# A change to a kernel

A Trainium2 kernel in Tile. Each change is traced through the code before it is run; then its result is given, and at the end why.

## The inputs

From the reference program:

~~~python
D_MODEL = 2048
BATCH = 1
SEQ = 256
DEPTH = 2
N_MEM = 256
W_MEM = D_MODEL // 4
W_CONV = (D_MODEL - W_MEM) // 2
W_DIFF = D_MODEL - W_MEM - W_CONV
W_MIX = W_CONV + W_DIFF + W_MEM
CONV_GROUP_DIM = 128
CONV_GROUPS = W_CONV // CONV_GROUP_DIM
CONV_WIDTH = 3
DIFF_V_DIM = 128
DIFF_HALF_DIM = 64
DIFF_HEADS = W_DIFF // DIFF_V_DIM
MEM_HEAD_DIM = 128
MEM_HEADS = W_MEM // MEM_HEAD_DIM
Q_BLOCK = 128
EPS = 1e-6
SPLIT_SIZES = (W_CONV, W_CONV, W_CONV, W_CONV,
               W_DIFF, W_DIFF, W_DIFF, W_DIFF,
               W_MEM, W_MEM)
IN_COLS = sum(SPLIT_SIZES)
DEPTH_2 = 1
HEAD_DIM_A = 64
HQ_A = 16
HKV_A = 4
GQA_GROUP = HQ_A // HKV_A
WINDOW = 128
ROPE_THETA = 10000.0
H_B = 4
DK_B = D_MODEL // 2 // H_B
DV_B = D_MODEL // H_B
GK_RANK = 16
GK_NORMALIZER = 16.0
CHUNK = 64
D_FF = ((8 * D_MODEL // 3 + 255) // 256) * 256
Q_A = HQ_A * HEAD_DIM_A
KV_A = HKV_A * HEAD_DIM_A
QK_B = H_B * DK_B
V_B = H_B * DV_B
IN_COLS_2 = sum(SPLIT_SIZES_2)
def setup_inputs(seed=0):
    out = dict(first_inputs(seed))
    for name, value in second_inputs(seed + 1).items():
        if name != "x":
            out[name + "_2"] = value
    return out
def setup_inputs(seed=0):
    import zlib
    import numpy as np
    out = dict(_drawn_inputs(seed))
    spreads = {}
    factors = {'conv_b': 5.091,
     'diff_q_norm_g': 6.739,
     'diff_k_norm_g': 6.667,
     'lambda_q1': 4.217,
     'lambda_q2': 2.691,
     'lambda_k2': 3.854,
     'diff_head_norm_g': 7.338,
     'mem_norm_g': 8.0,
     'mem_q_norm_g': 8.0,
     'mem_k_norm_g': 8.0,
     'mix_norm_pre_2': 6.053,
     'mix_norm_post_2': 44.014,
     'attn_sinks_2': 64.0,
     'b_gk_2': 5.108,
     'gla_norm_2': 42.31,
     'ffn_norm_pre_2': 36.432,
     'ffn_norm_post_2': 53.999,
     'conv_b_2': 36.984}
    for name, (base, spread) in spreads.items():
        noise = np.random.default_rng([zlib.crc32(name.encode()), seed]).standard_normal(out[name].shape)
        drawn = base * np.exp(spread * noise) if base else spread * noise
        out[name] = jnp.asarray(drawn.astype(out[name].dtype))
    for name, factor in factors.items():
        out[name] = (out[name] * factor).astype(out[name].dtype)
    return out
~~~

## The kernel

This version passes the check below. Parts that the changes do not touch are left out, as marked.

~~~python
from collections import deque
import concourse.bass as bass
import concourse.tile as tile
from concourse import mybir
F32 = mybir.dt.float32
F32R = mybir.dt.float32r
I32 = mybir.dt.int32
U32 = mybir.dt.uint32
AF = mybir.ActivationFunctionType
ALU = mybir.AluOpType
AX = mybir.AxisListType
P = 128
D = 2048
EPS = 1e-6
NEG = -1.0e30
TWO_PI = 6.283185307179586
PI_F = 3.1415925
C_ID, C_ONE, C_INV, C_SWA, C_SCAN, C_GLA, C_SUM, C_DIST, C_END = 0, 128, 256, 288, 672, 928, 1056, 1184, 1696
R_NORMG, R_MEMG, R_C, R_MIXPRE, R_FFNPRE, R_BGK, R_GLA = (0, 16), (32, 48), 64, 80, 96, 112, 120
R_POS, R_CW, R_CB, R_HG, R_MQ, R_MK, R_DQ, R_DK, R_MIXPOST, R_FFNPOST = (
    128, 130, 166, 178, 180, 182, 184, 186, 188, 204)
R_BMOD, R_CW2, R_CB2 = 256, 352, 616
DFF = 5632
NFF = DFF // P
N2 = 11792
def host_constants(np):
# ... lines 27 to 42 left out
    c[:, C_DIST:C_DIST + 512] = dd.reshape(P, 512)
# ... lines 44 to 52 left out
def lay_pieces(np, name, w):
    layers, rows, n = w.shape
    out, c0 = np.empty((layers, rows * n), w.dtype), 0
    for width in cuts(name, n):
        src = w[:, :, c0:c0 + width].reshape(layers, -1, row_tiles(width), P, width).transpose(0, 1, 3, 2, 4)
# ... lines 58 to 61 left out
class Weight:
# ... lines 63 to 67 left out
    def piece(self, k0, kt, c0, n):
        assert self.chunks[c0] == n and kt == row_tiles(n) and k0 % kt == 0
        at = self.rows * c0 + k0 * P * n
        return self.ap[at:at + kt * P * n].rearrange("(p k n) -> p k n", p=P, k=kt)
class Slots:
# ... lines 73 to 79 left out
    def get(self, shape=None, dtype=F32):
        i = self.free.popleft()
        self.uid += 1
        t = self.pool.tile(shape or [P, self.cols], dtype, tag=f"{self.tag}{i}", name=f"{self.tag}{i}_{self.uid}")
        self.owner[id(t)] = (i, t)
        return t
    def put(self, *ts):
        for t in ts:
            i, _ = self.owner.pop(id(t))
            self.free.append(i)
# ... lines 90 to 101 left out
class Metered:
    def __init__(self, nc):
# ... lines 104 to 107 left out
        self.side = Meter(nc.tensor, self.spent, "p", 0.0, 0.00083)
class Item:
    def __init__(self, kind, fn, src=None, kt=0, n=0):
        self.kind, self.fn, self.src, self.kt, self.n = kind, fn, src, kt, n
        self.time = 0.00253 * kt * max(n, 64)
        self.place = None
class Kernel:
# ... lines 115 to 122 stand in the diff
        self.evac, self.held, self.urgent, self.bg = [], [], [], deque()
        self.credit = {"v": 0.0, "s": 0.0}
        self.uid = 0
        self.users = deque([None, None], 2)
        self.heavy = False
        self.st = {}
        self.written = set()
    def nm(self, s):
        self.uid += 1
        return f"{s}_{self.uid}"
    def weight(self, name, l=0, rows=D):
# ... lines 134 to 140 stand in the diff
        dens = [(self.HEAVY if self.items[i].heavy else 1.0) * self.items[i].time for i in idx]
        step, have = sum(dens) / n_mod, 0.0
        at = {}
        for i, d in zip(idx, dens):
            have += d
            while have >= step - 1e-9 and n_mod:
                at.setdefault(i, []).append(self.mod_queue.popleft())
                have -= step
                n_mod -= 1
        new = self.items[:first]
        for i in range(first, len(self.items)):
            new.extend(at.get(i, []))
            new.append(self.items[i])
        self.items = new
    def run(self):
        src = [it for it in self.items if it.src is not None]
        widx = [j for j, it in enumerate(src) if it.kind == "w"]
# ... lines 158 to 167 stand in the diff
                if it.place:
                    it.hi, it.lo = it.place()
# ... lines 170 to 177 stand in the diff
                load(j + self.RB)
        state["l"] = 0
        def load_to(n):
            while state["l"] < min(n, self.RB, len(src)):
                load(state["l"])
                state["l"] += 1
        def consume_to(n):
            while state["c"] < n:
                consume(state["c"])
                state["c"] += 1
        self.load_to, self.consume_to = load_to, consume_to
        wi = 0
        for it in self.items:
            if it.kind == "do":
                it.fn()
                continue
            load_to(self.RB)
            if it.kind == "mod":
                while state["c"] <= it.pos:
# ... lines 197 to 204 left out
            it.fn(it.hi, it.lo)
# ... lines 206 to 231 left out
        for _ in range(100000):
# ... lines 233 to 242 left out
    def pieces(self, w, c0, n, ks, kt, mm, done, at=()):
        for pi in range(0, len(ks), kt):
            src = w.piece(ks[pi], kt, c0, n)
# ... lines 246 to 258 left out
        while self.users[i] in self.held:
            self.tick(100.0, False)
        return self.psA.tile(shape, F32, tag="acc", name=self.nm("acc"))
    def gemm_as(self, w, c0, n, ks, xT, done, k_at=None, at=()):
        nc, st = self.nc, {}
        def mm(i, k, hi, lo, s, e):
# ... lines 265 to 267 left out
            kt = k_at(k) if k_at else k
# ... lines 269 to 275 left out
    def gemm_halves(self, w, c0, ks, xT, done, place=None):
# ... lines 277 to 285 left out
        def half(tb, i, e):
            xh, xl = xT()
            hi, lo = box["w"][i]
# ... lines 289 to 293 left out
        def last():
# ... lines 295 to 301 left out
    def gemm_ws(self, w, c0, n, ks, xT, done, kt=2, at=()):
        nc, st = self.nc, {}
# ... lines 304 to 316 left out
    def gemm_wsu(self, w, c0, n, xT, done, at=(), banks=False):
        nc, st = self.nc, {}
# ... lines 319 to 335 left out
    def rstd(self, out, ss, inv_n, n):
        self.nc.vector.tensor_scalar(out=out, in0=ss, scalar1=inv_n, scalar2=EPS, op0=ALU.mult, op1=ALU.add)
        self.nc.gpsimd.tensor_tensor(out=out, in0=out, in1=self.mhalf[:, :n], op=ALU.pow)
    def square_sum(self, src, out):
        self.nc.scalar.activation(out=self.junk[:, :src.free_size()], in_=src, func=AF.Square, accum_out=out)
# ... lines 341 to 344 left out
    def split_plain(self, hi, lo, src):
        self.nc.scalar.copy(hi, src)
        self.nc.vector.tensor_tensor(out=lo, in0=src, in1=hi.bitcast(F32), op=ALU.subtract)
    def transpose(self, out, in_):
        self.nc.side.transpose(out, in_, self.ident)
    def bank(self, *shape):
        t = self.ps.get([P, 512])
        return t
    def setup(self, ctx):
        nc, tc, a = self.nc, self.tc, self.a
        pool = lambda name, **k: ctx.enter_context(tc.tile_pool(name=name, bufs=1, **k))
        self.cp = pool("consts")
# ... lines 357 to 359 left out
        self.scr = {n: dp.tile(s, F32, tag=n, name=n) for n, s in (
            ("x1", [2 * P, D]), ("x2", [2 * P, D]), ("x3", [2 * P, D]), ("gp1", [D]), ("gp2", [D]))}
        self.psA = ctx.enter_context(tc.tile_pool(name="psA", bufs=2, space=bass.MemoryType.PSUM))
        psB = pool("psB", space=bass.MemoryType.PSUM)
        self.ps = Slots(psB, "pb", 4, 512)
        self.tm = Slots(self.ap, "tm", 4, 1024)
        self.sm = Slots(self.cp, "sm", 14, 16)
        self.t1 = Slots(self.ap, "t1k", 2, 256)
        cst = self.cp.tile([P, C_DIST], F32, tag="cst", name="cst")
        self.cst = cst
        self.ident = cst[:, C_ID:C_ID + P]
        self.ones = cst[:, C_ONE:C_ONE + P]
        self.junk = self.cp.tile([P, 512], mybir.dt.bfloat16, tag="junk", name="junk")
        self.mhalf = self.cp.tile([P, 16], F32, tag="mhalf", name="mhalf")
# ... lines 374 to 382 stand in the diff
        self.d2 = Slots(self.lp, "d2k", 2, 512)
        self.dist = self.lp.tile([P, 512], F32, tag="dist", name="dist")
    def params(self):
        nc, a = self.nc, self.a
        nc.sync.dma_start(out=self.cols[:, 64:], in_=a["cols"][:, 64:])
        pos = self.sm_tile("pos_i", [P, 2], I32)
        nc.sync.dma_start(out=pos, in_=a["pos_cols"])
        yield
        for _ in range(6):
            yield
        nc.vector.tensor_copy(self.col(R_POS, 2), pos)
        th = self.sm.get()
        nc.scalar.activation(out=th, in_=self.col(R_C, 16), func=AF.Tanh, scale=0.5)
        nc.vector.scalar_tensor_tensor(out=self.ca, in0=th, scalar=1.0, in1=self.col(R_C, 16), op0=ALU.add, op1=ALU.mult)
        nc.vector.tensor_scalar(out=self.ca, in0=self.ca, scalar1=0.5, scalar2=None, op0=ALU.mult)
        self.sm.put(th)
        yield
        for l in range(2):
            for j, (r, s) in enumerate(((R_DQ, 0.125), (R_MQ, P ** -0.5), (R_HG, 1.0 - self.lam_init(l)))):
                nc.vector.tensor_scalar(out=self.sg[:, 3 * l + j:3 * l + j + 1], in0=self.col(r + l), scalar1=s,
                                        scalar2=None, op0=ALU.mult)
        yield
        self.st["params"] = True
    def params_attn(self):
        nc, a = self.nc, self.a
        nc.sync.dma_start(out=self.dist, in_=a["consts"][:, C_DIST:C_DIST + 512])
        lv = self.e2.get([P, 2, 2, 2, 64])
# ... lines 410 to 412 left out
        for _ in range(5):
# ... lines 414 to 434 left out
        for tb in range(2):
# ... lines 436 to 457 left out
    def plan_mod(self):
# ... lines 459 to 461 left out
        for j in range(24):
            box = {}
            for k0 in range(0, 16, 2):
# ... lines 465 to 479 left out
                src = w.piece(k0, 2, j * 512, 512)
# ... lines 481 to 500 left out
        pt = self.bank()
# ... lines 502 to 510 left out
    def mod_row(self, gcol, postcol, dst):
# ... lines 512 to 514 left out
        for _ in range(3):
            yield
        pt = self.bank()
        self.transpose(pt[:16, :P], gp)
        row = self.t1.get([P, 256])
        nc.vector.tensor_copy(row[:16, :P], pt[:16, :P])
        self.sm.put(gp)
        self.ps.put(pt)
        nc.sync.dma_start(out=dst.rearrange("(k p) -> k p", p=P), in_=row[:16, :P])
        self.t1.put(row)
    def xT_chunk(self, xc, n, gbase, hi, lo):
        for pr in range(2):
            pt = self.bank()
# ... lines 528 to 532 left out
            for j in range(2):
                self.nc.scalar.activation(out=hi[:, k + j], in_=pt[:, j * 256:j * 256 + 256], func=AF.Identity,
                                          scale=self.col(gbase + k + j))
            for j in range(2):
                self.nc.vector.scalar_tensor_tensor(out=lo[:, k + j], in0=pt[:, j * 256:j * 256 + 256],
                                                    scalar=self.col(gbase + k + j), in1=hi[:, k + j].bitcast(F32),
# ... lines 539 to 551 stand in the diff
            nc.vector.tensor_scalar(out=dg[:, tb], in0=self.ident, scalar1=r[:, tb:tb + 1], scalar2=None, op0=ALU.mult)
        yield
        pt = self.bank()
        nc.side.matmul(pt[:, :256], self.ones, dg.rearrange("p a b -> p (a b)"), start=True, stop=True)
        st["x_norm"] = True
        R = st["R"]
        nc.vector.tensor_copy(R[:, 0], pt[:, :256])
        nc.vector.tensor_scalar(out=R[:, 1], in0=R[:, 0], scalar1=0.5, scalar2=None, op0=ALU.mult)
        nc.vector.tensor_tensor(out=R[:, 2], in0=R[:, 0], in1=R[:, 0], op=ALU.mult)
        self.t1.put(dg)
        self.ps.put(pt)
    def t_load(self, t, name, n):
        m = t.shape[1]
        self.nc.sync.dma_start(out=t, in_=self.a[name][n * P:(n + m) * P].rearrange("(k p) t -> p k t", p=P))
    def split_gain(self, xT, src, k, gbase):
        hi, lo = xT
        for j in range(src.shape[1]):
            i = k + j
            g = self.col(gbase + i)
            self.nc.scalar.activation(out=hi[:, i], in_=src[:, j], func=AF.Identity, scale=g)
            self.nc.vector.scalar_tensor_tensor(out=lo[:, i], in0=src[:, j], scalar=g, in1=hi[:, i].bitcast(F32),
                                                op0=ALU.mult, op1=ALU.subtract)
    def xT_loads(self):
        raw = self.st["xraw"] = self.ap.tile([P, 16, 256], F32, tag="X16", name="xraw")
        self.t_load(raw[:, 0:2], "x_t", 0)
        self.nc.sync.dma_start(out=self.cols[:, :64], in_=self.a["cols"][:, :64])
        self.load_to(1)
        self.t_load(raw[:, 2:4], "x_t", 2)
# ... lines 580 to 648 stand in the diff
        ng = 512 // group
        while not self.tm.ok():
            yield
        t = self.tm.get([P, 2, 512])
        for tb in range(2):
            nc.scalar.activation(out=t[:, tb], in_=acc[:, tb], func=AF.Identity, scale=scale[:, tb:tb + 1])
# ... lines 655 to 657 left out
        sq = self.tm.get([P, 2, 512])
        nc.scalar.activation(out=sq, in_=t, func=AF.Square)
        s = self.sm.get([P, 16])
        sv = s[:, :2 * ng]
        nc.vector.tensor_reduce(out=sv, in_=sq.rearrange("p t (g d) -> p (t g) d", d=group), axis=AX.X, op=ALU.add)
        self.tm.put(sq)
        self.rstd(sv, sv, 1.0 / group, 2 * ng)
# ... lines 665 to 671 left out
        while not self.st.get("params"):
            yield
        for pr in range(2):
            pt = self.bank()
# ... lines 676 to 680 left out
            nc.scalar.activation(out=dst, in_=pt, func=AF.Identity, scale=g)
            self.ps.put(pt)
            yield
        self.tm.put(t)
    def silu_rows(self, dst, ps, scale):
# ... lines 686 to 688 left out
        nc.scalar.activation(out=dst, in_=ps, func=AF.Identity, scale=scale)
        nc.scalar.activation(out=th[:, :n], in_=ps, func=AF.Tanh, scale=scale)
        nc.vector.scalar_tensor_tensor(out=dst, in0=th[:, :n], scalar=1.0, in1=dst, op0=ALU.add, op1=ALU.mult)
        self.e2.put(th)
    def junk2(self):
        return self.e2.get()
    def layer(self, l, last):
        nc, st, a = self.nc, self.st, self.a
# ... lines 697 to 699 left out
        xT = lambda: st["xT"]
        def begin():
            st["memT"] = [self.ap.tile([P, 16, 256], F32R, tag=t, name=self.nm(t)) for t in ("C", "D")]
            if l == 0:
                st["r"] = self.lp.tile([P, 2], F32, tag="r", name="r", bufs=2)
                st["rh"] = self.lp.tile([P, 2], F32, tag="rh", name="rh", bufs=2)
# ... lines 706 to 712 stand in the diff
            self.await_tasks("params")
            if l == 0:
                self.urgent.append(self.params_attn())
            else:
                self.urgent.append(self.params_rope())
            st["dv"] = self.lp.tile([P, 2, 768], F32, tag="dv", name=self.nm("dv"))
            st["dg"] = self.lp.tile([P, 2, 768], F32, tag="dg", name=self.nm("dg"))
        self.do(begin)
        def qk_tiles():
            big = self.ap.tile([P, 4096], F32, tag="X16", name=self.nm("qk"))
            st["qT"] = big[:, 0:1536].rearrange("p (h t) -> p h t", t=256)
            st["kT"] = big[:, 1536:3072].rearrange("p (h t) -> p h t", t=256)
            st["mqT"] = big[:, 3072:4096].rearrange("p (h t) -> p h t", t=256)
        def ev_qk(c):
            def dst(j):
                i = 4 * c + j
                if i < 6:
# ... lines 730 to 739 stand in the diff
            def g(acc):
                yield
                for tb in range(2):
                    r, rh = st["r"][:, tb:tb + 1], st["rh"][:, tb:tb + 1]
                    if c == 3:
                        nc.scalar.activation(out=st["dv"][:, tb, 0:512], in_=acc[:, tb], func=AF.Identity, scale=r)
                    elif c == 4:
                        nc.scalar.activation(out=st["dv"][:, tb, 512:768], in_=acc[:, tb, 0:256], func=AF.Identity, scale=r)
# ... lines 748 to 751 left out
                if c == 5:
                    for h in range(6):
                        self.bg.append(self.diff_head(l, h))
            return g
        def ev_mq(acc):
            yield from self.normed_chunk(acc, st["r"], P, [
                (st["mqT"][:, j:j + 2].rearrange("p h t -> p (h t)"), self.sg[:, 3 * l + 1:3 * l + 2]) for j in (0, 2)])
            st["mq_done"] = l
        def ev_mk(acc):
            while not st.get(f"mem{l}"):
                yield
            st["mkT"] = self.lp.tile([P, 4, 256], F32, tag="mkT", name=self.nm("mkT"))
            yield from self.normed_chunk(acc, st["rmem"], P, [
                (st["mkT"][:, j:j + 2].rearrange("p h t -> p (h t)"), self.col(R_MK + l)) for j in (0, 2)])
        def ev_mv(acc):
            yield
            st["mv"] = self.lp.tile([P, 2, 512], F32, tag="mv", name=self.nm("mv"))
            for tb in range(2):
                nc.scalar.activation(out=st["mv"][:, tb], in_=acc[:, tb], func=AF.Identity,
                                     scale=st["rmem"][:, tb:tb + 1])
        def ev_mg(acc):
            yield
            st["mg"] = self.lp.tile([P, 4, 256], F32, tag="mg", name=self.nm("mg"))
            for pr in range(2):
                sl = slice(2 * pr, 2 * pr + 2)
                mg = st["mg"][:, sl]
                nc.vector.tensor_tensor(out=mg, in0=acc[:, sl], in1=self.bc(st["R"][:, 1], 2), op=ALU.mult)
                while not self.e2.ok():
                    yield
                th = self.e2.get([P, 2, 256])
                nc.scalar.activation(out=th, in_=mg, func=AF.Tanh)
                nc.vector.scalar_tensor_tensor(out=self.fl(mg), in0=self.fl(th), scalar=1.0, in1=self.fl(mg),
                                               op0=ALU.add, op1=ALU.mult)
                self.e2.put(th)
                yield
            for h in range(4):
                self.bg.append(self.mem_head(l, h))
# ... lines 789 to 795 stand in the diff
        self.do(begin_v)
        for c in (3, 4):
            self.gemm_as(w_in, 3072 + 512 * c, 512, K16, xT, ev_v(c))
        self.do(lambda: self.await_tasks(f"memT{l}"))
        mT = lambda: st["memT"]
        self.gemm_as(w_mkv, 0, 512, K16, mT, ev_mk)
        self.gemm_as(w_mkv, 512, 512, K16, mT, ev_mv)
        def yT():
            st["yT"] = [self.ap.tile([P, 16, 256], F32R, tag=t, name=self.nm(t)) for t in ("C", "D")]
        self.do(yT)
        self.gemm_as(w_in, 3072 + 512 * 5, 512, K16, xT, ev_v(5))
        self.gemm_as(w_in, 6144, 512, K16, xT, ev_mq)
        self.heavy = True
        self.gemm_ws(w_in, 6656, 512, K16, xT, ev_mg)
        for c in range(6):
            self.gemm_ws(w_in, 512 * c, 512, K16, xT, lambda acc, c=c: self.conv_chunk(l, c, acc))
        self.heavy = False
        ks = list(range(6, 16)) + list(range(6))
        def out_begin():
            for _ in range(1000):
# ... lines 816 to 818 left out
            st["X"] = self.ap.tile([P, 2, D], F32, tag="X16", name=self.nm("X"))
            st["ss"] = self.sm.get([P, 2, 4])
            st["r"] = self.lp.tile([P, 2], F32, tag="r", name=self.nm("r"), bufs=2)
            st["rh"] = self.lp.tile([P, 2], F32, tag="rh", name=self.nm("rh"), bufs=2)
            if last:
                self.await_tasks(*[f"mod{j}" for j in range(8)])
                self.shifted("G1", R_MIXPRE, 16, 0)
                st["raw"] = [self.lp.tile([P, 4, 256], F32, tag=t, name=self.nm("raw")) for t in ("dv", "dg", "mkT", "mg")]
            else:
                st["xT2"] = [self.ap.tile([P, 16, 256], F32R, tag=t, name=self.nm(t)) for t in ("A", "B")]
            self.evac.append(self.load_x(xsrc))
        self.do(out_begin)
        def ev_out(n):
            def g(acc):
                c = slice(n * 512, n * 512 + 512)
                while f"xo{n}" not in st:
                    yield
                xo = st.pop(f"xo{n}")
                X = st["X"]
                nc.vector.tensor_tensor(out=X[:, :, c], in0=acc, in1=xo, op=ALU.add)
                self.tm.put(xo)
                yield "free"
                for tb in range(2):
                    self.square_sum(X[:, tb, c], st["ss"][:, tb, n:n + 1])
                dst = self.scr["x2"] if last else self.scr["x1"]
                self.written.add("x2" if last else "x1")
                nc.sync.dma_start(out=dst[:, c].rearrange("(t p) d -> p t d", p=P), in_=X[:, :, c])
                if last:
                    yield from self.raw_chunk(X[:, :, c], n, st["raw"][n])
                    if n == 3:
                        yield from self.shift_norm()
# ... lines 850 to 856 stand in the diff
            self.gemm_as(w_out, 512 * n, 512, ks, lambda: st["yT"], ev_out(n), at=at)
        def end():
            if not last:
                st["xT"] = st["xT2"]
        self.do(end)
    def load_x(self, src, pause=5):
        for n in range(4):
# ... lines 864 to 866 left out
            self.nc.sync.dma_start(out=t, in_=src[:, n * 512:n * 512 + 512].rearrange("(t p) d -> p t d", p=P))
            self.st[f"xo{n}"] = t
            for _ in range(pause):
# ... lines 870 to 876 left out
    def conv_chunk(self, l, c, acc):
        nc, st = self.nc, self.st
        R = st["R"]
        yield
        if c == 0:
            st["cv"] = [self.tm.get([P, 4, 256]) for _ in range(4)]
        ax, bx = (st["cv"][0], st["cv"][1]), (st["cv"][2], st["cv"][3])
        def at(buf, i, n):
            return buf[0][:, i:i + n] if i < 4 else buf[1][:, i - 4:i - 4 + n]
        def pair(j):
# ... lines 887 to 913 left out
            else:
# ... lines 915 to 923 left out
                hi, lo = [y[:, t:t + 2] for y in st["yT"]]
# ... lines 925 to 936 left out
        nc, st = self.nc, self.st
# ... lines 938 to 942 left out
        nm = self.sm.get([P, 2, 2])
# ... lines 944 to 962 left out
        for tb in range(2):
# ... lines 964 to 974 left out
        pt = self.bank()
        for kt in range(2):
# ... lines 977 to 985 left out
        pt = self.bank()
        for tb in range(2):
# ... lines 988 to 990 left out
        ss = self.sm.get([P, 2])
        for tb in range(2):
# ... lines 993 to 995 left out
        for tb in range(2):
# ... lines 997 to 1003 left out
        pt = self.bank()
        for tb in range(2):
# ... lines 1006 to 1010 left out
        nc, st = self.nc, self.st
# ... lines 1012 to 1014 left out
        nm, se = self.sm.get([P, 2]), self.sm.get([P, 2])
        pt = self.bank()
        for tb in range(2):
# ... lines 1018 to 1020 left out
        for tb in range(2):
# ... lines 1022 to 1026 left out
        for tb in range(2):
# ... lines 1028 to 1034 left out
        pt = self.bank()
        for kt in range(2):
# ... lines 1037 to 1045 left out
        pt = self.bank()
        for kt in range(2):
# ... lines 1048 to 1050 left out
        nc.vector.tensor_tensor(out=y, in0=pt[:, :256], in1=st["mg"][:, h], op=ALU.mult)
# ... lines 1052 to 1054 left out
    def shifted(self, name, pre, sc, sh):
        nc, st = self.nc, self.st
# ... lines 1057 to 1061 left out
        hi, lo = [t[:, :, 256:258] for t in st["uT"]]
# ... lines 1063 to 1066 left out
        nc, st = self.nc, self.st
        G, (hi, lo) = st["G"], st["uT"]
# ... lines 1069 to 1095 left out
    def shift_norm(self):
        nc, st = self.nc, self.st
        ss, sh, raws = st.pop("ss"), st["sh"], st["raw"]
# ... lines 1099 to 1102 left out
        for tb in range(2):
# ... lines 1104 to 1106 left out
        pt = self.bank()
# ... lines 1108 to 1113 left out
        hi, lo = [self.ap.tile([P, 16, 256], F32R, tag=t, name=self.nm(t)) for t in ("C", "D")]
# ... lines 1115 to 1128 left out
        nc, st = self.nc, self.st
# ... lines 1130 to 1138 left out
    def rope(self, dst, acc, tb, nh, pairs):
        nc = self.nc
        x = acc[:, tb, 0:64 * nh]
        if pairs:
            xv = x.rearrange("p (h a d) -> p h a d", h=2, d=64)
            dv = dst[:, tb, 0:64 * nh].rearrange("p (a h d) -> p h a d", h=2, d=64)
# ... lines 1145 to 1147 left out
        else:
            xv = x.rearrange("p (h d) -> p h d", d=64)
            dv = dst[:, tb, 0:64 * nh].rearrange("p (h d) -> p h d", d=64)
# ... lines 1151 to 1184 left out
        nc, st = self.nc, self.st
        nc.scalar.copy(st["va"], acc[:, :, 256:512])
        t = self.tm.get([P, 2, 512])
        for tb in range(2):
            self.rope(t, acc, tb, 4, False)
        yield "free"
        pt = self.bank()
# ... lines 1192 to 1203 left out
        nc, st = self.nc, self.st
# ... lines 1205 to 1274 left out
        pt = self.bank()
# ... lines 1276 to 1284 left out
        nc, st = self.nc, self.st
# ... lines 1286 to 1341 left out
    def gla_pair(self, c):
        nc, st = self.nc, self.st
# ... lines 1344 to 1346 left out
        for hh in range(2):
# ... lines 1348 to 1385 left out
            first = True
# ... lines 1387 to 1393 left out
            ):
                for t in range(2):
                    nc.side.matmul(pt[:, o], lt[:, t], rt[:, t], start=first, stop=t == 1, skip_group_check=True)
                    first = False
# ... lines 1398 to 1482 left out
    def ev_branch(self, n, b):
        def g(acc):
# ... lines 1485 to 1491 left out
            if b:
                m = st.pop(f"g0{n}")
                st.pop(f"g1{n}")
                for pr in range(2):
# ... lines 1496 to 1498 left out
                    hi, lo = st["mT"][0][:, d], st["mT"][1][:, d]
# ... lines 1500 to 1510 left out
    def mixer(self):
        nc, st, a = self.nc, self.st, self.a
# ... lines 1513 to 1545 left out
        def begin():
            self.await_tasks("h_ready", bg=False)
            self.phase.close()
            self.gp = phase.enter_context(self.tc.tile_pool(name="gp", bufs=1))
# ... lines 1550 to 1564 left out
        self.gemm_ws(w, 5632, 16, K16, hT, self.ev_gk, kt=16)
# ... lines 1566 to 1591 left out
        def out_begin():
            st["X"] = self.ap.tile([P, 2, D], F32, tag="X16", name=self.nm("y"))
# ... lines 1594 to 1618 left out
        for n in range(3):
            at = () if n else [None] * 6 + [lambda: self.await_tasks("merged3", bg=False)]
# ... lines 1621 to 1628 left out
        def ev_last(acc):
            c = slice(1536, 2048)
            X, ss, gp = st["X"], st["ss"], st["gp1"].pop(0)
# ... lines 1632 to 1651 left out
    def open_f(self):
        self.phase.close()
        self.fp = self.phase.enter_context(self.tc.tile_pool(name="fp", bufs=1))
        self.gpr = Slots(self.fp, "gpr", 4, 512)
        self.t2 = Slots(self.fp, "t2k", 2, 512)
        self.st["raw"] = [self.fp.tile([P, 4, 256], F32, tag=f"raw{n}", name=self.nm("raw")) for n in range(4)]
# ... lines 1658 to 1660 left out
        nc, st = self.nc, self.st
# ... lines 1662 to 1666 left out
    def residual(self):
        nc, st = self.nc, self.st
        X, ss = st["X"], st["ss"]
# ... lines 1670 to 1687 left out
    def ffn(self):
        nc, st, a = self.nc, self.st, self.a
# ... lines 1690 to 1726 left out
        def ev_val_u(hh):
            def g(acc):
# ... lines 1729 to 1736 left out
                if hh:
# ... lines 1738 to 1741 left out
                    hi, lo = st["gv"]
# ... lines 1743 to 1754 left out
        def ev_val(i, part):
            def g(acc):
# ... lines 1757 to 1762 left out
                hi, lo = st["gv"]
# ... lines 1764 to 1828 left out
        for part in range(3):
# ... lines 1830 to 1839 left out
            def down(part=part):
                if part == 2:
                    st["ss"] = self.sm.get([P, 2, 4])
                    self.evac.append(self.load_x(self.scr["x3"]))
            self.do(down)
            ks = list(range(16 * part, min(16 * part + 16, 44)))
            last = [None] * (len(ks) // 2 - 2) + [lambda i=chunks[-1]: self.await_tasks(f"gv{i}", bg=False)]
            for n in range(4 if part < 2 else 3):
                self.gemm_as(wd, 512 * n, 512, ks, lambda: st["gv"], ev_down(n, part), k_at=lambda k, p=part: k - 16 * p,
                             at=() if n else last)
        self.gemm_halves(wd, 1536, ks, lambda: st["gv"], final)
    def build(self):
        from contextlib import ExitStack
        self.plan_mod()
        a = self.a
        with ExitStack() as ctx:
            self.setup(ctx)
            phase = self.phase = ctx.enter_context(ExitStack())
# ... lines 1858 to 1868 stand in the diff
                self.spread_mod(first, 32, 0.7, 24)
            self.run()
            for n, o in (self.dbg or {}).items():
                if n in self.scr and n in self.written:
                    self.nc.sync.dma_start(out=o, in_=self.scr[n])
# ... lines 1874 to 1880 stand in the diff
_COLS = [
    "norm_g", "mem_norm_g", "c_2", "mix_norm_pre_2", "ffn_norm_pre_2", "b_gk_2", "gla_norm_2", None, "conv_w", "conv_b",
    "diff_head_norm_g", "mem_q_norm_g", "mem_k_norm_g", "diff_q_norm_g", "diff_k_norm_g", "mix_norm_post_2",
    "ffn_norm_post_2", None, "b_mod_2", "conv_w_2", "conv_b_2",
]
def lay_out(np, inputs):
    arrays = {name: np.ascontiguousarray(inputs[name]) for name in _INS}
# ... lines 1888 to 1890 left out
    for name in _COLS:
        if name is None:
            n = sum(len(r) for r in rows)
            rows.append(np.zeros(((R_CW if n < R_CW else R_BMOD) - n, P), np.float32))
        else:
            v = inputs[name]
            rows.append(np.concatenate([v, v], 1) if v.shape[-1] == P // 2 else v.reshape(-1, P))
# ... lines 1898 to 1901 left out
    arrays["x_t"] = np.ascontiguousarray(inputs["x"][0].T)
    arrays["mem_t"] = np.ascontiguousarray(inputs["mem"][0].T)
    arrays["consts"] = host_constants(np)
# ... lines 1905 to 1920 left out
~~~

## The check

Each version is built for the chip and then run in the instruction-level simulator with its race detector on. The run must end, and the outputs must be finite and agree with the reference within bounds. A version can fail by a data race, a semaphore race, a deadlock, NaN or inf, wrong values, a read of memory that it has not written, or a refusal by the build. The simulator fills memory that was never written with NaN and refuses most reads of bytes that still belong to an earlier tile. Tile gives a tile its slot at its first write; tiles of one tag take their slots in the order in which the code first writes them, while other ready work may be reordered; a deadlock over slots is found when the kernel is built. The race detector takes semaphore waits and drains, with what follows from them, as order. Queue order serves between TensorE's matmuls and transposes, except in the row-tile case below; on another engine it does not order a compute instruction's write after an earlier compute instruction's read, whatever the distance. It also counts as data races, when nothing orders them, two engines on one PSUM bank and 32-partition quadrant, reads included; two matmuls from different row tiles of one tiling mode into one bank and quadrant; and two Pool instructions in which different Q7 cores both read or both write the same 16 partitions, the cores being counted from each operand's start partition. A wait on an engine's compute instruction covers its earlier compute instructions. Most reads of SBUF or PSUM bytes last written under another tensor's name are refused, padding included.

## Change 1, to the kernel above

~~~diff
--- before.py
+++ after.py
@@ -115,8 +115,8 @@
     RB = 4
     HB = 4
     NBG = 3
-    CAP = 4.0
-    DEBT = 8.0
+    CAP = 4.5
+    DEBT = 10.0
     def __init__(self, nc, tc, a, out, scr, phases=("L0", "L1", "B2", "FFN")):
         self.nc, self.tc, self.a, self.out, self.dbg, self.phases = Metered(nc), tc, a, out, scr, phases
         self.items = []
@@ -134,7 +134,7 @@
         return Weight(self.a[name][l], name, rows)
     def do(self, fn):
         self.items.append(Item("do", fn))
-    HEAVY = 0.5
+    HEAVY = 0.45
     def spread_mod(self, first, n_mod, part, skip):
         idx = [i for i in range(first, len(self.items)) if self.items[i].kind == "w"]
         idx = idx[skip:int(part * len(idx))]
@@ -158,10 +158,14 @@
         state = {"c": 0}
         for j, it in enumerate(src):
             it.pos = j
+        def cut(j):
+            kt = src[j].kt
+            return [slice(k, k + 1) for k in range(kt)] if j < 4 else [slice(0, kt)]
         def load(j):
             it = src[j]
             it.raw = self.wp.tile([P, it.kt, it.n], F32, tag="raw", name=self.nm("raw"), bufs=self.RB)
-            self.nc.sync.dma_start(out=it.raw, in_=it.src)
+            for k in cut(j):
+                self.nc.sync.dma_start(out=it.raw[:, k], in_=it.src[:, k])
         def consume(j):
             it = src[j]
             if it.kind == "w":
@@ -170,8 +174,10 @@
                 else:
                     it.hi = self.wp.tile([P, it.kt, it.n], F32R, tag="hi", name=self.nm("hi"), bufs=self.HB)
                     it.lo = self.wp.tile([P, it.kt, it.n], F32R, tag="lo", name=self.nm("lo"), bufs=self.HB)
-                self.nc.scalar.copy(it.hi, it.raw)
-                self.nc.vector.tensor_tensor(out=it.lo, in0=it.raw, in1=it.hi.bitcast(F32), op=ALU.subtract)
+                for k in cut(j):
+                    self.nc.scalar.copy(it.hi[:, k], it.raw[:, k])
+                    self.nc.vector.tensor_tensor(out=it.lo[:, k], in0=it.raw[:, k], in1=it.hi[:, k].bitcast(F32),
+                                                 op=ALU.subtract)
             else:
                 it.fn(it.raw)
             if j + self.RB < len(src):
@@ -374,9 +380,16 @@
         self.cols = self.cp.tile([P, 704], F32, tag="cols", name="cols")
         self.modT = self.cp.tile([P, 96], F32, tag="modT", name="modT")
         nc.vector.memset(self.mhalf, -0.5)
-        nc.scalar.activation(out=self.junk[:, :16], in_=self.mhalf, func=AF.Identity)
         self.sg = self.sm_tile("sg", [P, 6])
         self.ca = self.sm_tile("ca", [P, 16])
+        nc.scalar.activation(out=self.ca, in_=self.mhalf, func=AF.Identity)
+        self.warm_up()
+    def warm_up(self):
+        self.nc.vector.memset(self.junk, 0.0)
+        pt = self.bank()
+        for _ in range(9):
+            self.nc.tensor.matmul(pt, self.junk[:, :P], self.junk, start=True, stop=True)
+        self.ps.put(pt)
     def open_l(self):
         self.lp = self.phase.enter_context(self.tc.tile_pool(name="lp", bufs=1))
         self.e2 = Slots(self.lp, "e2k", 4, 512)
@@ -539,13 +552,11 @@
                                                     op0=ALU.mult, op1=ALU.subtract)
             self.ps.put(pt)
             yield
-    def x_norm(self, ss):
+    def x_norm(self, s):
         nc, st = self.nc, self.st
         r, rh = st["r"], st["rh"]
-        s = self.sm.get([P, 2])
-        nc.vector.tensor_reduce(out=s, in_=ss, axis=AX.X, op=ALU.add)
         self.rstd(r, s, 1.0 / D, 2)
-        self.sm.put(s, ss)
+        self.sm.put(s)
         nc.vector.tensor_scalar(out=rh, in0=r, scalar1=0.5, scalar2=None, op0=ALU.mult)
         dg = self.t1.get([P, 2, P])
         for tb in range(2):
@@ -580,69 +591,83 @@
         for n in range(1, 3):
             self.load_to(2 * n)
             self.t_load(raw[:, 4 * n:4 * n + 4], "x_t", 4 * n)
-    def row_load(self, name, n, tag):
-        t = self.lp.tile([P, 2, 512], F32, tag=tag, name=self.nm("row"))
-        self.nc.sync.dma_start(out=t, in_=self.a[name][0][:, n * 512:n * 512 + 512].rearrange("(t p) d -> p t d", p=P))
-        return t
-    def x_first(self, n):
-        for k in (4 * n, 4 * n + 2):
-            self.split_gain(self.st["xT"], self.st["xraw"][:, k:k + 2], k, R_NORMG[0])
-            if k == 0:
-                self.consume_to(1)
-                self.t_load(self.st["xraw"][:, 12:16], "x_t", 12)
-        if n == 0:
+    def x_piece(self, i):
+        xT, raw = self.st["xT"], self.st["xraw"]
+        def split(k, n):
+            for j in range(k, k + n, 2):
+                self.split_gain(xT, raw[:, j:j + 2], j, R_NORMG[0])
+                self.add_squares(raw[:, j:j + 2], j == 0, j == 14)
+        if i == 0:
+            split(0, 2)
+            self.consume_to(1)
+            split(2, 2)
+            self.consume_to(2)
+            self.t_load(raw[:, 12:16], "x_t", 12)
+            split(4, 4)
+        elif i == 1:
+            split(8, 4)
+        elif i == 3:
+            split(12, 4)
+        elif i == 5:
+            self.nc.sync.dma_start(out=self.cst, in_=self.a["consts"][:, :C_DIST])
+            self.evac.append(self.params())
+            self.evac.append(self.x_sums())
+    def add_squares(self, src, first, last):
+        mult = lambda out: self.nc.gpsimd.tensor_tensor(out=out, in0=src, in1=src, op=ALU.mult)
+        if first:
+            self.st["sq"] = self.e2.get([P, 2, 256])
+            mult(self.st["sq"])
             return
-        if n == 1:
-            self.nc.sync.dma_start(out=self.cst, in_=self.a["consts"][:, :C_DIST])
-        else:
-            for i in (2 * n - 4, 2 * n - 3):
-                self.st[f"row{i}"] = self.row_load("x", i, ("dv", "mkT", "mv", "mg")[i])
-        if n == 3:
-            self.evac.append(self.x_rows())
-    def x_rows(self):
-        ss = self.sm.get([P, 2, 4])
-        yield
-        for n in range(4):
-            yield
-            t = self.st.pop(f"row{n}")
-            for tb in range(2):
-                self.square_sum(t[:, tb], ss[:, tb, n:n + 1])
-            yield
-        yield from self.x_norm(ss)
+        t, sq = self.e2.get([P, 2, 256]), self.st["sq"]
+        mult(t)
+        self.nc.gpsimd.tensor_tensor(out=sq, in0=sq, in1=t, op=ALU.add)
+        self.e2.put(t)
+        if last:
+            self.nc.gpsimd.tensor_tensor(out=sq[:, 0], in0=sq[:, 0], in1=sq[:, 1], op=ALU.add)
+    def column_sums(self):
+        pt, sq = self.bank(), self.st.pop("sq")
+        for tb in range(2):
+            self.nc.side.matmul(pt[:, tb:tb + 1], sq[:, 0, tb * P:tb * P + P], self.ones[:, 0:1], start=True, stop=True)
+        self.e2.put(sq)
+        return pt
+    def x_sums(self):
+        for _ in range(4):
+            yield
+        pt = self.column_sums()
+        s = self.sm.get([P, 2])
+        self.nc.vector.tensor_copy(s, pt[:, 0:2])
+        self.ps.put(pt)
+        yield from self.x_norm(s)
         self.urgent.append(self.mem_first(0))
     def mem_first(self, l):
         nc, st = self.nc, self.st
-        loads, tiles = 4 if l else 8, {}
+        tiles = {}
         def load(i):
-            tag = ("mkT", "mv", "mg")[i % 3]
-            if i < 4:
-                tiles[i] = self.lp.tile([P, 4, 256], F32, tag=tag, name=self.nm("mem"))
-                self.t_load(tiles[i], "mem_t", 4 * i)
-            else:
-                tiles[i] = self.row_load("mem", i - 4, tag)
+            tiles[i] = self.lp.tile([P, 4, 256], F32, tag=("mkT", "mv", "mg")[i % 3], name=self.nm("mem"))
+            self.t_load(tiles[i], "mem_t", 4 * i)
         for i in range(2):
             load(i)
             yield
         for _ in range(3):
             yield
-        ss = None if l else self.sm.get([P, 2, 4])
-        for i in range(loads):
-            if i + 2 < loads:
+        for i in range(4):
+            if i < 2:
                 load(i + 2)
             t = tiles.pop(i)
             for h in range(2):
-                if i < 4:
-                    self.split_gain(st["memT"], t[:, 2 * h:2 * h + 2], 4 * i + 2 * h, R_MEMG[l])
-                else:
-                    self.square_sum(t[:, h], ss[:, h, i - 4:i - 3])
-                yield
-            if i == 3:
-                st[f"memT{l}"] = True
+                half = t[:, 2 * h:2 * h + 2]
+                self.split_gain(st["memT"], half, 4 * i + 2 * h, R_MEMG[l])
+                if l == 0:
+                    self.add_squares(half, i == h == 0, i == 3 and h == 1)
+                yield
+        st[f"memT{l}"] = True
         if l == 0:
+            for _ in range(4):
+                yield
+            pt = self.column_sums()
             st["rmem"] = self.sm_tile("rmem", [P, 2])
-            nc.vector.tensor_reduce(out=st["rmem"], in_=ss, axis=AX.X, op=ALU.add)
-            self.rstd(st["rmem"], st["rmem"], 1.0 / D, 2)
-            self.sm.put(ss)
+            self.rstd(st["rmem"], pt[:, 0:2], 1.0 / D, 2)
+            self.ps.put(pt)
         st[f"mem{l}"] = True
     def normed_chunk(self, acc, scale, group, dsts):
         nc = self.nc
@@ -706,7 +731,6 @@
                 st["R"] = self.lp.tile([P, 3, 256], F32, tag="R", name="R")
                 st["xT"] = [self.ap.tile([P, 16, 256], F32R, tag=t, name=self.nm(t)) for t in ("A", "B")]
                 self.xT_loads()
-                self.evac.append(self.params())
             if l:
                 self.bg.append(self.mem_first(l))
         def begin_v():
@@ -730,10 +754,11 @@
                     return st["qT"][:, i:i + 2].rearrange("p h t -> p (h t)"), self.sg[:, 3 * l:3 * l + 1]
                 return st["kT"][:, i - 6:i - 4].rearrange("p h t -> p (h t)"), self.col(R_DK + l)
             def g(acc):
-                while not st.get("x_norm"):
+                while not (st.get("x_norm") and (c == 0 or st.get("qk") == l)):
                     yield
                 if c == 0:
                     qk_tiles()
+                    st["qk"] = l
                 yield from self.normed_chunk(acc, st["r"], 64, [dst(0), dst(2)])
             return g
         def ev_v(c):
@@ -789,7 +814,7 @@
         for c in range(3):
             at = ()
             if l == 0 and c == 0:
-                at = [(lambda n=(i + 1) // 2: self.x_first(n)) if i in (0, 1, 3, 5) else None for i in range(6)]
+                at = [lambda i=i: self.x_piece(i) for i in range(8)]
             elif l == 0 and c == 1:
                 at = [None] * 7 + [lambda: self.await_tasks("params", bg=False)]
             self.gemm_as(w_in, 3072 + 512 * c, 512, K16, xT, ev_qk(c), at=at)
@@ -850,7 +875,10 @@
                 else:
                     yield from self.xT_chunk(X[:, :, c], n, R_NORMG[1], *st["xT2"])
                     if n == 3:
-                        yield from self.x_norm(st.pop("ss"))
+                        s, ss = self.sm.get([P, 2]), st.pop("ss")
+                        nc.vector.tensor_reduce(out=s, in_=ss, axis=AX.X, op=ALU.add)
+                        self.sm.put(ss)
+                        yield from self.x_norm(s)
             return g
         for n in range(4):
             at = [None] * 6 + [lambda: self.await_tasks(f"conv{l}", bg=False)] if n == 0 else ()
@@ -1858,11 +1886,11 @@
             self.open_l()
             for l in range(2):
                 self.layer(l, last=l == 1)
-            self.spread_mod(0, 64, 0.88, 32)
+            self.spread_mod(0, 64, 0.85, 36)
             if "B2" in self.phases:
                 first = len(self.items)
                 self.mixer()
-                self.spread_mod(first, 96, 0.88, 16)
+                self.spread_mod(first, 96, 0.91, 20)
             if "FFN" in self.phases:
                 first = len(self.items)
                 self.ffn()
@@ -1874,7 +1902,7 @@
 def emit(nc, tc, a, out, scr, phases=("L0", "L1", "B2", "FFN")):
     with tc.manual_schedule():
         Kernel(nc, tc, a, out, scr, phases).build()
-_INS = ["x", "mem", "attn_sinks_2", "w_gk_up_2"]
+_INS = ["x", "attn_sinks_2", "w_gk_up_2"]
 _WEIGHTS = [
     "w_in", "w_mem_kv", "w_out", "w_mod_2", "w_in_2", "w_branch_attn_2", "w_branch_gla_2", "w_out_2", "w_up_2", "w_down_2",
 ]
~~~

### Trace

1. Hunks in order.
- `CAP`, `DEBT`, `HEAVY`: pacing constants.
- `run`: `cut(j)` splits the load and the hi/lo conversion of sources 0..3 by k; tags raw, hi, lo.
- `setup`: the first ACT op writes `ca` instead of `junk`; `warm_up` adds a memset of `junk` and nine matmuls into one pb bank.
- `x_norm(s)`: takes finished sums.
- `row_load`, `x_first` and `x_rows` go; `x_piece`, `add_squares`, `column_sums` and `x_sums` come (e2k slots, a pb bank, sm). The `cst` load and `params` move to piece 5.
- `mem_first`: 4 loads instead of 8; sums through `column_sums`.
- `ev_qk`: c 1 and 2 also wait for `st["qk"] == l`.
- `ev_out`: does the reduction itself.
- `spread_mod`: new arguments. `_INS`: loses "mem".

2. Split loads. The first sources are `w_in` pieces of the first qk chunk, because no mod item stands before w item 36. A 512-wide piece has kt=2 (`w.piece(k0, 2, j * 512, 512)`), so `cut(0)` gives slices 0:1 and 1:2, and `it.raw[:, k]` and `it.src[:, k]` are both [128,1,512]. For j=4 and later the slice is 0:kt, the whole tile. Every k of raw is written, and hi and lo are written for the same k. Does `load(4)` reuse raw slot 0 too early? It is issued after both slices of piece 0 have been converted, at `if j + self.RB < len(src)`, and Tile tracks the slot's accessors. Closed.

3. `warm_up`. `self.ps` and `junk` exist before this line. `nc.vector.memset(self.junk, 0.0)` writes all 512 bf16 columns before the PE reads them. The operands are [128,128] and [128,512] bf16, and the output is one fp32 bank of 512 columns, the limit that the Trainium skill gives in its PSUM page. The nine writes come from one engine and one row tile, in queue order. Nothing reads `pt`; the next tile of that pb tag waits for its release. Later `square_sum` writes `junk` on ACT, a write after a PE read in a tracked tile. `ca` and `mhalf` are both [128,16], `ca` is created one line earlier, and `params` overwrites `ca` in full. Whether `Metered` exposes `tensor` is in lines left out; only `side` is visible as an added name.

4. `x_piece` coverage. Piece i needs k = 2i and 2i+1. Call 0 splits k 0..7, call 1 splits 8..11, call 3 splits 12..15. Piece 0 needs 0,1; piece 3 needs 6,7 (call 0); piece 4 needs 8,9 (call 1); piece 6 needs 12,13 (call 3). All come earlier. Raw 0:4 and 4:12 are loaded in `xT_loads`, and 12:16 in call 0 before call 3 reads it. The gains are columns 0..15, loaded by `cols[:, :64]`. `consume_to(2)` takes hi buffers 0 and 1 of 4, with no matmul needed. Sync-queue waits: load(4) and load(5) wait for the conversions of pieces 0 and 1, whose loads were issued earlier. No cycle.

5. `add_squares`. j runs 0, 2, 4, ..., 14: the first call creates `sq`, seven calls add, and at 14 `sq[:, 0]` takes `sq[:, 1]`. The 16 k tiles of [128,256] are each counted once. The operands are SBUF on GpSimd, so PSUM is not touched. GpSimd writes and then reads the same partitions in every op, and Tile adds the waits. e2 has 4 slots: `sq` plus a `t` returned in the same call make 2.

6. `column_sums`. The stationary operand is `sq[:, 0, 0:128]`, then 128:256; the moving one is `ones[:, 0:1]`. The output `pt[token, tb]` is the sum over feature partitions. That is the (t p) token order of `r`. Is `ones` written? The `cst` DMA is issued in call 5, before `x_sums` is appended, and the read is tracked. Is it 1.0? `x_norm` already spreads `r` by multiplying a diagonal with it, which requires that. Does the second `start=True` destroy column 0? The Trainium skill (PSUM) says that `first_mm` clears bits, not data, and neither column accumulates afterwards. The values stay. The DVE read of `pt[:, 0:2]` comes before `ps.put`.

7. `x_norm` callers. `x_sums` passes an sm tile, which is put once. `ev_out` gets `s`, reduces [128,2,4] to [128,2], puts `ss`, and passes `s`. `x_norm` no longer puts `ss`, so there is no double put.

8. Task order. `params` now starts at piece 5 of c=0; its first blocking await is at c=1, piece 7. Nothing printed reads `sg` or columns 64 and above earlier: `normed_chunk` waits for "params". `ev_qk(1)` waits for `qk == l`, set by c=0 right after `qk_tiles()`; c=0 itself waits only for `x_norm`, so there is no cycle. In layer 1 the old value 0 differs from 1, so c=1 cannot use layer 0's tiles. `ev_v(3)` reads `r` without a wait for `x_norm`; psA has two buffers, so its acc needs `ev_qk(1)` released, which needed `x_norm`. Closed.

9. `mem_first`. Loads 0 and 1 use mkT and mv; load 2 (mg) comes at i=0; load 3 (mkT) at i=1, after tile 0's two halves were read. `first` is true at i=h=0 and `last` at i=3, h=1. The previous `sq` was popped by `x_sums` before this task was queued. `rstd` reads the PSUM sums on DVE; its GpSimd op reads only SBUF (`rmem` and `mhalf`). `mem0` is set last and `ev_mk` waits for it. Here `sq` is held across yields, and `add_squares` takes `t` without `ok()`. Could four slots run out? `params_attn` holds `lv`; `silu_rows` returns its own `th`; the heads are queued only at c=5, whose acc needs `ev_mk` released and thus `mem0`. Visible holders are sq, lv and th, leaving one for t. Further holders in lines 410 to 434 cannot be seen.

10. Removed data. `a["mem"]` was read only by the deleted `row_load`; `mem_t` comes from `inputs["mem"]`. `x` stays for `load_x`.

11. Spreads. Each layer has 14 chunks of `w_in`, 2 of `w_mkv` and 4 of `w_out`, 8 pieces each: 160 w items, 320 in all. 0.85 of them is 272, and `out_begin` of layer 1 stands at 160 + 128 = 288, so mod0..7 are out before its await. For the mixer, 96 items end at 0.91 instead of 0.88. Awaits of mod8..19 inside the mixer are in lines left out (between 1513 and 1628), so an await that now precedes its last mod items cannot be excluded or shown.

12. Weighing. No printed line yields a fault. The riskiest new access is the `column_sums` read of `ones` and `sq`, closed by the `cst` DMA issued in call 5 and by `if last` folding the halves first. Residual risk: the mixer's later mod placement and unseen e2 holders, both of which would stop the build. The forecast is a pass.

Verdict before the run: it passes the check (chance of passing: 82 in 100).

### Result

The version passed the check.

## Why change 1 passed

A near version read memory that it had not written, or went out of bounds:

~~~text
RuntimeError: Attempt to read data for sbuf tensor A_3_106 (id: 19) accessed memory that's uninitialized
~~~

From that version to this one (the hunks that bear on the fault; 10 others are left out):

~~~diff
--- before.py
+++ after.py
@@ -16,6 +16,4 @@
 TWO_PI = 6.283185307179586
 PI_F = 3.1415925
-WARM = 7
-CUTN, RP = 1, (4, 5, 6, 7)
 C_ID, C_ONE, C_INV, C_SWA, C_SCAN, C_GLA, C_SUM, C_DIST, C_END = 0, 128, 256, 288, 672, 928, 1056, 1184, 1696
 R_NORMG, R_MEMG, R_C, R_MIXPRE, R_FFNPRE, R_BGK, R_GLA = (0, 16), (32, 48), 64, 80, 96, 112, 120
@@ -596,43 +592,58 @@
             self.load_to(2 * n)
             self.t_load(raw[:, 4 * n:4 * n + 4], "x_t", 4 * n)
-    def row_load(self, name, n, tag):
-        t = self.lp.tile([P, 2, 512], F32, tag=tag, name=self.nm("row"))
-        self.nc.sync.dma_start(out=t, in_=self.a[name][0][:, n * 512:n * 512 + 512].rearrange("(t p) d -> p t d", p=P))
-        return t
-    def x_first(self, n):
-        for k in (4 * n, 4 * n + 2):
-            self.split_gain(self.st["xT"], self.st["xraw"][:, k:k + 2], k, R_NORMG[0])
-            if k == 0:
-                self.consume_to(1)
-                self.t_load(self.st["xraw"][:, 12:16], "x_t", 12)
-        if n == 0:
+    def x_piece(self, i):
+        xT, raw = self.st["xT"], self.st["xraw"]
+        def split(k, n):
+            for j in range(k, k + n, 2):
+                self.split_gain(xT, raw[:, j:j + 2], j, R_NORMG[0])
+                self.add_squares(raw[:, j:j + 2], j == 0, j == 14)
+        if i == 0:
+            split(0, 2)
+            self.consume_to(1)
+            split(2, 2)
+            self.consume_to(2)
+            self.t_load(raw[:, 12:16], "x_t", 12)
+            split(4, 4)
+        elif i == 1:
+            split(8, 4)
+        elif i == 3:
+            split(12, 4)
+        elif i == 5:
+            self.nc.sync.dma_start(out=self.cst, in_=self.a["consts"][:, :C_DIST])
+            self.evac.append(self.params())
+            self.evac.append(self.x_sums())
+    def add_squares(self, src, first, last):
+        mult = lambda out: self.nc.gpsimd.tensor_tensor(out=out, in0=src, in1=src, op=ALU.mult)
+        if first:
+            self.st["sq"] = self.e2.get([P, 2, 256])
+            mult(self.st["sq"])
             return
-        if n == 1:
-            self.nc.sync.dma_start(out=self.cst, in_=self.a["consts"][:, :C_DIST])
-    def x_row(self, i):
-        self.st[f"row{i}"] = self.row_load("x", i, ("dv", "mkT", "mv", "mg")[i])
-        if i == 3:
-            self.evac.append(self.x_rows())
-    def x_rows(self):
-        ss = self.sm.get([P, 2, 4])
-        yield
-        for n in range(4):
-            yield
-            t = self.st.pop(f"row{n}")
-            for tb in range(2):
-                self.square_sum(t[:, tb], ss[:, tb, n:n + 1])
-            yield
-        yield from self.x_norm(ss)
+        t, sq = self.e2.get([P, 2, 256]), self.st["sq"]
+        mult(t)
+        self.nc.gpsimd.tensor_tensor(out=sq, in0=sq, in1=t, op=ALU.add)
+        self.e2.put(t)
+        if last:
+            self.nc.gpsimd.tensor_tensor(out=sq[:, 0], in0=sq[:, 0], in1=sq[:, 1], op=ALU.add)
+    def column_sums(self):
+        pt, sq = self.bank(), self.st.pop("sq")
+        for tb in range(2):
+            self.nc.side.matmul(pt[:, tb:tb + 1], sq[:, 0, tb * P:tb * P + P], self.ones[:, 0:1], start=True, stop=True)
+        self.e2.put(sq)
+        return pt
+    def x_sums(self):
+        for _ in range(4):
+            yield
+        pt = self.column_sums()
+        s = self.sm.get([P, 2])
+        self.nc.vector.tensor_copy(s, pt[:, 0:2])
+        self.ps.put(pt)
+        yield from self.x_norm(s)
         self.urgent.append(self.mem_first(0))
     def mem_first(self, l):
         nc, st = self.nc, self.st
-        loads, tiles = 4 if l else 8, {}
+        tiles = {}
         def load(i):
-            tag = ("mkT", "mv", "mg")[i % 3]
-            if i < 4:
-                tiles[i] = self.lp.tile([P, 4, 256], F32, tag=tag, name=self.nm("mem"))
-                self.t_load(tiles[i], "mem_t", 4 * i)
-            else:
-                tiles[i] = self.row_load("mem", i - 4, tag)
+            tiles[i] = self.lp.tile([P, 4, 256], F32, tag=("mkT", "mv", "mg")[i % 3], name=self.nm("mem"))
+            self.t_load(tiles[i], "mem_t", 4 * i)
         for i in range(2):
             load(i)
@@ -805,13 +815,7 @@
             at = ()
             if l == 0 and c == 0:
-                at = [(lambda n=(i + 1) // 2: self.x_first(n)) if i in (0, 1, 3, 5) else None for i in range(8)]
-                for i, p in enumerate(RP):
-                    if p < 8:
-                        at[p] = lambda i=i: self.x_row(i)
+                at = [lambda i=i: self.x_piece(i) for i in range(8)]
             elif l == 0 and c == 1:
                 at = [None] * 7 + [lambda: self.await_tasks("params", bg=False)]
-                for i, p in enumerate(RP):
-                    if p >= 8:
-                        at[p - 8] = lambda i=i: self.x_row(i)
             self.gemm_as(w_in, 3072 + 512 * c, 512, K16, xT, ev_qk(c), at=at)
         self.do(begin_v)
~~~

The place most easily broken is the cover of `xT`: each k tile of A and B must be split before the first qk chunk's matmuls read it. Here `at = [lambda i=i: self.x_piece(i) for i in range(8)]` is set once. Call 0 splits k 0 to 7, call 1 splits 8 to 11, and `elif i == 3:` with `split(12, 4)` splits 12 to 15. Piece 6 is the first to need 12 and 13.

The near version put `x_first(n)` at indices 0, 1, 3 and 5, with n = 0, 1, 2, 3. Then `for i, p in enumerate(RP):` with `RP = (4, 5, 6, 7)` stored `x_row` at 4 to 7. Index 5 held `x_first(3)`, the only call that split k 12 and 14, two tiles each. It was overwritten by `x_row(1)`, so k 12 to 15 of A and B were never written. The message names A as uninitialized. The reader is likely a matmul of piece 6; the message does not name it.

The kernel before the change kept `x_first(3)` at index 5, with no second writer of that entry. The rule is the check's: most reads of never-written bytes are refused, as this one was. The new `x_piece` holds split, row-free sums and the `cst` load in one function, and no second store to the list follows, so no list entry is lost.

On a chip. No chip run of this version is shown, and a pass in the simulator leaves that open.

The trace in hindsight. Step 4 decided it: it listed k 0 to 15 against the pieces and found each split in time, which is what the near version lacked. Step 12 ranked the `column_sums` read as riskiest, though the near run broke on the cover of step 4. The pass settles, for this build and run, the doubts resting on left-out lines: `Metered` offering `tensor` (step 3), further e2k holders in `params_attn` (step 9), and the mixer's awaits against the later mod items (step 11). Recounted: 14 + 2 + 4 = 20 chunks of 8 pieces, 160 per layer, 320 in all; 0.85 gives 272, before 288.

To carry over. When work that fills a tile is hung on a list of per-piece hooks, write out the final list after every assignment and check that each k tile is still filled before the piece that reads it; a second store to one index drops the first hook silently.
